# A change to a kernel

A Trainium2 kernel in Tile for eight cores. Each change is traced through the code before it is run; then its result is given, and at the end why.

## The inputs

From the reference program:

~~~python
D_MODEL = 4096
BATCH = 1
SEQ = 256
DEPTH = 1
CHUNK = 64
LEFT_CHUNKS = 8
BAND = LEFT_CHUNKS + 1
ATT_WIDTH = D_MODEL // 2
CONV_WIDTH = D_MODEL - ATT_WIDTH
N_HEADS = 16
HEAD_DIM = ATT_WIDTH // N_HEADS
MAX_REL = 256
CONV_K = 31
PLE_DIM = 256
EPS = 1e-6
NEG_INF = -1e30
IN_COLS = 4 * ATT_WIDTH + 3 * CONV_WIDTH
kernel_name = "hymba_chunked_attn_conformer_conv_block"
_drawn_inputs = setup_float32
def setup_float32(seed: int = 0) -> dict:
    key = jax.random.key(0)
    ks = jax.random.split(key, 20)
    n = jax.random.normal
    f = jnp.float32
    return {
        "x": n(ks[0], (BATCH, SEQ, D_MODEL), f),
        "p": n(ks[1], (DEPTH, BATCH, SEQ, PLE_DIM), f),
        "norm_in_g": 1.0 + 0.05 * n(ks[2], (DEPTH, D_MODEL), f),
        "w_in": n(ks[3], (DEPTH, D_MODEL, IN_COLS), f) * D_MODEL ** -0.5,
        "rel_table": 0.1 * n(ks[4], (DEPTH, N_HEADS, 2 * MAX_REL + 1), f),
        "w_dw": n(ks[5], (DEPTH, CONV_K, CONV_WIDTH), f) * CONV_K ** -0.5,
        "b_dw": 0.02 * n(ks[6], (DEPTH, CONV_WIDTH), f),
        "conv_ln_g": 1.0 + 0.05 * n(ks[7], (DEPTH, CONV_WIDTH), f),
        "conv_ln_b": 0.02 * n(ks[8], (DEPTH, CONV_WIDTH), f),
        "w_pw": n(ks[9], (DEPTH, CONV_WIDTH, CONV_WIDTH), f) * CONV_WIDTH ** -0.5,
        "b_pw": 0.02 * n(ks[10], (DEPTH, CONV_WIDTH), f),
        "attn_out_g": 1.0 + 0.05 * n(ks[11], (DEPTH, ATT_WIDTH), f),
        "conv_out_g": 1.0 + 0.05 * n(ks[12], (DEPTH, CONV_WIDTH), f),
        "w_out": n(ks[13], (DEPTH, D_MODEL, D_MODEL), f) * D_MODEL ** -0.5,
        "ple_norm_g": 1.0 + 0.05 * n(ks[14], (DEPTH, D_MODEL), f),
        "w_ple_gate": n(ks[15], (DEPTH, D_MODEL, D_MODEL), f) * D_MODEL ** -0.5,
        "b_ple_gate": 0.02 * n(ks[16], (DEPTH, D_MODEL), f),
        "w_ple": n(ks[17], (DEPTH, PLE_DIM, D_MODEL), f) * PLE_DIM ** -0.5,
        "final_g": 1.0 + 0.05 * n(ks[18], (D_MODEL,), f),
    }
def setup_float32(seed=0):
    import zlib
    import numpy as np
    out = dict(_drawn_inputs(seed))
    spreads = {}
    factors = {'b_dw': 3.814,
     'conv_ln_g': 2.827,
     'conv_ln_b': 8.0,
     'b_pw': 5.087,
     'attn_out_g': 3.434,
     'conv_out_g': 3.451,
     'ple_norm_g': 27.21,
     'b_ple_gate': 64.0}
    for name, (base, spread) in spreads.items():
        noise = np.random.default_rng([zlib.crc32(name.encode()), seed]).standard_normal(out[name].shape)
        drawn = base * np.exp(spread * noise) if base else spread * noise
        out[name] = __import__('jax').numpy.asarray(drawn.astype(out[name].dtype))
    for name, factor in factors.items():
        out[name] = (out[name] * factor).astype(out[name].dtype)
    return out
def setup_inputs():
    return {k: jnp.asarray(v).astype(jnp.bfloat16) for k, v in setup_float32(0).items()}
~~~

## The kernel

This version passes the check below.

~~~python
import concourse.bass as bass
import concourse.tile as tile
from concourse import mybir
from concourse.kernels.custom_comms.operand import DstId, remote_transfer
from concourse.libnrt import PhysicalAddress, get_dma_mask_from_physical, logical_to_physical_core_id
from concourse.masks import make_identity
BF = mybir.dt.bfloat16
F32 = mybir.dt.float32
AF = mybir.ActivationFunctionType
ALU = mybir.AluOpType
AX = mybir.AxisListType
ENG = mybir.EngineType
CORES = ("core_a", "core_b", "hbm")
EPS = 1e-6
NEG = -1e30
def input_shard_spec():
    return {
        "rel_table": (None, CORES, None),
        "w_dw": (None, None, CORES),
        "b_dw": (None, CORES),
        "conv_ln_g": (None, CORES),
        "conv_ln_b": (None, CORES),
        "w_pw": (None, None, CORES),
        "b_pw": (None, CORES),
        "attn_out_g": (None, CORES),
        "conv_out_g": (None, CORES),
        "w_out": (None, None, CORES),
        "ple_norm_g": (None, CORES),
        "w_ple_gate": (None, None, CORES),
        "b_ple_gate": (None, CORES),
        "w_ple": (None, None, CORES),
        "final_g": (CORES,),
    }
def kernel(tc: tile.TileContext, ins: dict, outs: list) -> None:
    nc = tc.nc
    out = outs[0]
    with (
        tc.sbuf_pool(name="const", bufs=1) as cp,
        tc.sbuf_pool(name="wgt", bufs=1) as wp,
        tc.sbuf_pool(name="work", bufs=1) as sb,
        tc.psum_pool(name="ps", bufs=1) as pp,
    ):
        _body(tc, nc, ins, out, cp, wp, sb, pp)
def _body(tc, nc, ins, out, cp, wp, sb, pp):
    x = ins["x"][0]
    w_in = ins["w_in"][0]
    pid = nc.sync.partition_id()
    def ct(shape, dt, name):
        return cp.tile(shape, dt, name=name, tag=name)
    def wt(shape, dt, name, tag=None, bufs=1):
        return sb.tile(shape, dt, name=name, tag=tag or name, bufs=bufs)
    def acc(name):
        return pp.tile([128, 512], F32, name=name, tag="acc", bufs=5)
    def trp(shape, dt, name):
        return pp.tile(shape, dt, name=name, tag="tr", bufs=3)
    def wchunk(shape, name):
        return wp.tile(shape, BF, name=name, tag="w", bufs=19)
    st_all = ct([128, 8, 4], F32, "st_all")
    s_full = ct([128, 8, 514], BF, "s_all")
    s_all = s_full[:, :, 0:512]
    ya_all = ct([128, 8, 516], BF, "ya_all")
    yc_all = ct([128, 8, 516], BF, "yc_all")
    h1_all = ct([128, 8, 514], BF, "h1_all")
    h_all = [s_full, h1_all]
    o_all = [ya_all[:], yc_all[:]]
    with (
        tc.manual_schedule(engines={ENG.PE, ENG.SP, ENG.DVE, ENG.Activation, ENG.Pool}),
        tc.collective(
            replica_groups=[list(range(8))],
            shared_outs=[t[:] for t in (st_all, s_full, ya_all, yc_all, h1_all)],
            sems=9,
        ) as cc,
    ):
        def exchange(i, dst, src):
            inc = cc.remote_dma_broadcast_einops(
                dst[:].bitcast(mybir.dt.uint16) if dst.dtype == BF else dst[:], src[:].bitcast(mybir.dt.uint16) if src.dtype == BF else src[:], remote_sem=cc.sems[i], repeat="R p f -> S p R f"
            )
            cc.wait_inc(cc.sems[i], inc, acquire=[dst[:]])
        vec0 = ct([32, 128], BF, "vec0")
        nc.scalar.dma_start(out=vec0[:], in_=ins["norm_in_g"][0].rearrange("(a b) -> a b", b=128))
        warm = ct([128, 512], BF, "warm")
        nc.vector.memset(warm[:], 0.0)
        wps = acc("warm_ps")
        for _ in range(6):
            nc.tensor.matmul(wps[:], lhsT=warm[:, 0:128], rhs=warm[:], start=True, stop=True)
        ident = ct([128, 128], BF, "ident")
        make_identity(nc, ident[:])
        xs, wa = [], []
        def load_g1(ci):
            xc = wt([128, 2, 512], BF, f"xs{ci}", "xs", 4)
            nc.sync.dma_start(out=xc[:], in_=x[:, ci * 512:(ci + 1) * 512].rearrange("(t p) k -> p t k", p=128))
            xs.append(xc)
            wc = wchunk([128, 4, 512], f"wa{ci}")
            for g in range(2):
                src = w_in[ci * 512:(ci + 1) * 512, bass.ds(pid * 256 + (8192 + 2048 * g), 256)]
                nc.sync.dma_start(out=wc[:, :, g * 256:(g + 1) * 256], in_=src.rearrange("(c p) n -> p c n", p=128))
            wa.append(wc)
        for ci in range(8):
            load_g1(ci)
        identf = ct([128, 128], F32, "identf")
        make_identity(nc, identf[:])
        antid = ct([128, 128], BF, "antid")
        nc.gpsimd.memset(antid[:], 0.0)
        nc.gpsimd.affine_select(out=antid[:], in_=antid[:], compare_op=ALU.not_equal, fill=1.0,
                                base=-127, pattern=[[1, 128]], channel_multiplier=1)
        onesf = ct([128, 128], F32, "onesf")
        nc.vector.memset(onesf[:], 1.0)
        onesb = ct([128, 1], BF, "onesb")
        nc.vector.memset(onesb[:], 1.0)
        mhalf = ct([128, 2], F32, "mhalf")
        nc.vector.memset(mhalf[:], -0.5)
        vec1 = ct([78, 128], BF, "vec1")
        nc.gpsimd.dma_start(out=vec1[0:62, :], in_=ins["w_dw"][0].rearrange("k (j p) -> (k j) p", p=128))
        row = 62
        vrow = {}
        for nm in ("b_dw", "conv_ln_g", "conv_ln_b", "b_pw", "attn_out_g", "conv_out_g", "ple_norm_g"):
            n = ins[nm].shape[1] // 128
            nc.gpsimd.dma_start(out=vec1[row:row + n, :], in_=ins[nm][0].rearrange("(a b) -> a b", b=128))
            vrow[nm] = row
            row += n
        hank = [ct([128, 256], BF, f"hank{h}") for h in range(2)]
        for h in range(2):
            base = ins["rel_table"][0, h:h + 1, 129:385]
            ap = bass.AP(base.tensor, base.offset, [[1, 128], [1, 256]])
            nc.gpsimd.dma_start(out=hank[h][:], in_=ap)
            nc.gpsimd.memset(hank[h][0:64, 0:64], NEG)
        p_sb = ct([128, 2, 256], BF, "p_sb")
        nc.gpsimd.dma_start(out=p_sb[:], in_=ins["p"][0, 0].rearrange("(t p) k -> p t k", p=128))
        b_bc = ct([128, 512], BF, "b_bc")
        nc.gpsimd.dma_start(out=b_bc[:], in_=ins["b_ple_gate"][0:1, :].broadcast_to([128, 512]))
        gf_bc = ct([128, 512], BF, "gf_bc")
        nc.gpsimd.dma_start(out=gf_bc[:], in_=ins["final_g"][:].unsqueeze(0).broadcast_to([128, 512]))
        def gate_dma(dma, behind):
            if behind is not None:
                tc.add_manual_dep(dma.ins, behind.ins.name, mybir.DependencyInfo(mybir.DependencyClass.Sync, mybir.DependencyReason.DATA),
                                  reason="the exchange goes first")
        def load_in(name, base, behind=None):
            tiles = []
            for c in range(4):
                t = wchunk([128, 8, 256], f"{name}{c}")
                src = w_in[c * 1024:(c + 1) * 1024, bass.ds(pid * 256 + base, 256)]
                gate_dma(nc.sync.dma_start(out=t[:], in_=src.rearrange("(c p) n -> p c n", p=128)), behind if c == 0 else None)
                tiles.append(t)
            return lambda kt: tiles[kt // 8][:, kt % 8, :]
        def load_512(name, w, cs, behind=None):
            for c in cs:
                t = wchunk([128, 4, 512], f"{name}{c}")
                gate_dma(nc.sync.dma_start(out=t[:], in_=w[c * 512:(c + 1) * 512, :].rearrange("(c p) n -> p c n", p=128)), behind if c == cs[0] else None)
                big[name].append(t)
        big = {"wo": [], "wg": []}
        wo = lambda kt: big["wo"][kt // 4][:, kt % 4, :]
        wg = lambda kt: big["wg"][kt // 4][:, kt % 4, :]
        wq = load_in("wq", 0)
        wk = load_in("wk", 2048)
        wv = load_in("wv", 4096)
        wza = load_in("wza", 6144)
        gin_ps = trp([128, 32], BF, "gin_ps")
        nc.tensor.transpose(gin_ps[:], vec0[:], ident[0:32, 0:32])
        gin = ct([128, 32], F32, "gin")
        nc.vector.tensor_copy(gin[:], gin_ps[:])
        xT = [ct([128, 256], BF, f"xT{k}") for k in range(32)]
        ssq = ct([128, 2, 8], F32, "ssq")
        def xpose(kt):
            ci, q = kt // 4, kt % 4
            tp = trp([128, 256], BF, f"xtp{kt}")
            for t in range(2):
                nc.tensor.transpose(tp[:, t * 128:(t + 1) * 128], xs[ci][:, t, q * 128:(q + 1) * 128], ident[:])
            nc.vector.tensor_scalar(out=xT[kt][:], in0=tp[:], scalar1=gin[:, kt:kt + 1], scalar2=None, op0=ALU.mult)
            if q == 0:
                for t in range(2):
                    jk = wt([128, 512], BF, f"sqj{kt}_{t}", "sqj", 2)
                    nc.scalar.activation(jk[:], xs[ci][:, t, :], AF.Square, accum_out=ssq[:, t, ci:ci + 1])
        def rsqrt_cols(name, ssum, n, width=2):
            ms = wt([128, width], F32, name + "_ms")
            nc.vector.tensor_scalar(out=ms[:], in0=ssum, scalar1=1.0 / n, scalar2=EPS, op0=ALU.mult, op1=ALU.add)
            r = wt([128, width], F32, name)
            nc.gpsimd.tensor_tensor(out=r[:], in0=ms[:], in1=mhalf[:, 0:width], op=ALU.pow)
            return r
        ag = [acc(f"ag{i}") for i in range(4)]
        for kt in range(34):
            if kt < 32:
                xpose(kt)
            if kt == 31:
                sx = wt([128, 2], F32, "sx")
                nc.vector.tensor_reduce(out=sx[:], in_=ssq[:], axis=AX.X, op=ALU.add)
                rx = rsqrt_cols("rx", sx[:], 4096)
                dgx = wt([128, 256], F32, "dgx")
                for t in range(2):
                    nc.vector.tensor_scalar(out=dgx[:, t * 128:(t + 1) * 128], in0=identf[:], scalar1=rx[:, t:t + 1], scalar2=None, op0=ALU.mult)
            k = kt - 2
            if k >= 0:
                for i in range(4):
                    nc.tensor.matmul(ag[i][:, 0:256], lhsT=wa[k // 4][:, k % 4, i * 128:(i + 1) * 128], rhs=xT[k][:],
                                     start=(k == 0), stop=(k == 31))
        rb_ps = trp([128, 256], F32, "rb_ps")
        nc.tensor.matmul(rb_ps[:], lhsT=onesf[:], rhs=dgx[:], start=True, stop=True)
        rb = ct([128, 256], F32, "rb")
        nc.vector.tensor_copy(rb[:], rb_ps[:])
        vec_ps = trp([128, 78], BF, "vec_ps")
        nc.tensor.transpose(vec_ps[:], vec1[:], ident[0:78, 0:78])
        vec = ct([128, 78], F32, "vec")
        nc.vector.tensor_copy(vec[:], vec_ps[:])
        hv = ct([128, 4], F32, "hv")
        r0 = vrow["conv_ln_g"]
        nc.vector.tensor_scalar(out=hv[:], in0=vec[:, r0:r0 + 4], scalar1=0.5, scalar2=None, op0=ALU.mult)
        def vcol(nm, j):
            return vec[:, vrow[nm] + j:vrow[nm] + j + 1]
        upad = ct([128, 2, 286], F32, "upad")
        nc.gpsimd.memset(upad[:, :, 0:30], 0.0)
        for j in (1, 0):
            gh = wt([128, 256], F32, f"gh{j}", "f1", 5)
            nc.vector.scalar_tensor_tensor(out=gh[:], in0=ag[2 + j][:, 0:256], scalar=0.5, in1=rb[:], op0=ALU.mult, op1=ALU.mult)
            th = wt([128, 256], F32, f"gth{j}", "th", 2)
            nc.scalar.activation(th[:], gh[:], AF.Tanh)
            ah = wt([128, 256], F32, f"ah{j}", "f1", 5)
            nc.vector.scalar_tensor_tensor(out=ah[:], in0=ag[j][:, 0:256], scalar=0.5, in1=rb[:], op0=ALU.mult, op1=ALU.mult)
            nc.vector.scalar_tensor_tensor(out=upad[:, j, 30:286], in0=th[:], scalar=1.0, in1=ah[:], op0=ALU.add, op1=ALU.mult)
        cacc = ct([128, 2, 256], F32, "cacc")
        cpool = ct([128, 256], F32, "cpool")
        ub = ct([128, 2, 256], BF, "ub")
        usq = ct([128, 2, 256], BF, "usq")
        cextra = ct([128, 256], F32, "cextra")
        cpool2 = ct([128, 256], F32, "cpool2")
        chains = [(0, cacc[:, 0, :], list(range(16))), (1, cacc[:, 1, :], list(range(11))), (0, cextra[:], list(range(16, 31)))]
        taps = []
        for i in range(16):
            for j, dst, ks in chains:
                if i < len(ks):
                    taps.append((j, dst, ks[i], i == 0))
        def run_taps(n):
            for j, dst, k, first in [taps.pop(0) for _ in range(min(n, len(taps)))]:
                src = upad[:, j, k:k + 256]
                w = vec[:, 2 * k + j:2 * k + j + 1]
                if k == 0:
                    nc.vector.tensor_scalar(out=dst, in0=src, scalar1=w, scalar2=vcol("b_dw", j), op0=ALU.mult, op1=ALU.add)
                elif first:
                    nc.vector.tensor_scalar(out=dst, in0=src, scalar1=w, scalar2=None, op0=ALU.mult)
                else:
                    nc.vector.scalar_tensor_tensor(out=dst, in0=src, scalar=w, in1=dst, op0=ALU.mult, op1=ALU.add)
        for k in range(11, 31):
            dst = cpool2 if k % 2 else cpool
            pr = dst if k < 13 else wt([128, 256], F32, f"pr{k}", "pr", 3)
            nc.scalar.activation(pr[:], upad[:, 1, k:k + 256], AF.Copy, scale=vec[:, 2 * k + 1:2 * k + 2])
            if k >= 13:
                nc.gpsimd.tensor_tensor(out=dst[:], in0=dst[:], in1=pr[:], op=ALU.add)
        nc.gpsimd.tensor_tensor(out=cpool[:], in0=cpool[:], in1=cpool2[:], op=ALU.add)
        run_taps(5)
        def proj_T(name, w, j):
            ps = acc(name)
            for kt in range(32):
                nc.tensor.matmul(ps[:, 0:256], lhsT=w(kt)[:, j * 128:(j + 1) * 128], rhs=xT[kt][:], start=(kt == 0), stop=(kt == 31))
            return ps
        qT, kT, v = [], [], []
        for j in range(2):
            ps = proj_T(f"q{j}", wq, j)
            t = ct([128, 256], BF, f"qT{j}")
            nc.vector.scalar_tensor_tensor(out=t[:], in0=ps[:, 0:256], scalar=128 ** -0.5, in1=rb[:], op0=ALU.mult, op1=ALU.mult)
            qT.append(t)
            run_taps(11)
        for j in range(2):
            ps = proj_T(f"k{j}", wk, j)
            t = ct([128, 256], BF, f"kT{j}")
            nc.vector.tensor_tensor(out=t[:], in0=ps[:, 0:256], in1=rb[:], op=ALU.mult)
            kT.append(t)
            run_taps(11)
        run_taps(100)
        nc.gpsimd.tensor_tensor(out=cacc[:, 1, :], in0=cacc[:, 1, :], in1=cpool[:], op=ALU.add)
        nc.scalar.copy(ub[:, 1, :], cacc[:, 1, :])
        nc.scalar.activation(usq[:, 1, :], cacc[:, 1, :], AF.Square)
        nc.vector.tensor_tensor(out=cacc[:, 0, :], in0=cacc[:, 0, :], in1=cextra[:], op=ALU.add)
        nc.vector.tensor_copy(ub[:, 0, :], cacc[:, 0, :])
        nc.scalar.activation(usq[:, 0, :], cacc[:, 0, :], AF.Square)
        def v_mm(t, ps, kts):
            for kt in kts:
                nc.tensor.matmul(ps[:, 0:256], lhsT=xT[kt][:, t * 128:(t + 1) * 128], rhs=wv(kt), start=(kt == 0), stop=(kt == 31))
        def v_out(t, ps):
            vt = ct([128, 256], BF, f"v{t}")
            nc.scalar.activation(vt[:], ps[:, 0:256], AF.Copy, scale=rx[:, t:t + 1])
            v.append(vt)
        vps = [acc("v0"), acc("v1")]
        v_mm(0, vps[0], range(32))
        v_mm(1, vps[1], range(12))
        st_ps = trp([128, 4], F32, "st_ps")
        for t in range(2):
            for i, src in enumerate((ub, usq)):
                for j in range(2):
                    nc.tensor.matmul(st_ps[:, 2 * i + t:2 * i + t + 1], lhsT=src[:, j, t * 128:(t + 1) * 128], rhs=onesb[:],
                                     start=(j == 0), stop=(j == 1))
        st = ct([128, 4], F32, "st")
        stcopy = nc.vector.tensor_copy(st[:], st_ps[:])
        exchange(0, st_all, st)
        wzc = load_in("wzc", 12288, behind=stcopy)
        wpw_t = []
        for c in range(2):
            t = wchunk([128, 8, 256], f"wpw{c}")
            nc.sync.dma_start(out=t[:], in_=ins["w_pw"][0, c * 1024:(c + 1) * 1024, :].rearrange("(c p) n -> p c n", p=128))
            wpw_t.append(t)
        wpw = lambda kt: wpw_t[kt // 8][:, kt % 8, :]
        v_mm(1, vps[1], range(12, 32))
        v_out(0, vps[0])
        v_out(1, vps[1])
        pT_ps = trp([128, 512], BF, "pT_ps")
        for c in range(2):
            for t in range(2):
                nc.tensor.transpose(pT_ps[:, c * 256 + t * 128:c * 256 + (t + 1) * 128], p_sb[:, t, c * 128:(c + 1) * 128], ident[:])
        pT = ct([128, 512], BF, "pT")
        nc.scalar.copy(pT[:], pT_ps[:])
        tot = wt([128, 4], F32, "lntot")
        nc.vector.tensor_reduce(out=tot[:], in_=st_all[:].rearrange("p r c -> p c r"), axis=AX.X, op=ALU.add)
        mean = wt([128, 2], F32, "lnmean")
        nc.vector.tensor_scalar(out=mean[:], in0=tot[:, 0:2], scalar1=1.0 / 2048, scalar2=None, op0=ALU.mult)
        nmsq = wt([128, 2], F32, "lnnmsq")
        nc.vector.scalar_tensor_tensor(out=nmsq[:], in0=mean[:], scalar=-2048.0, in1=mean[:], op0=ALU.mult, op1=ALU.mult)
        vs = wt([128, 2], F32, "lnvs")
        nc.vector.tensor_tensor(out=vs[:], in0=tot[:, 2:4], in1=nmsq[:], op=ALU.add)
        nc.vector.tensor_scalar(out=vs[:], in0=vs[:], scalar1=0.0, scalar2=None, op0=ALU.max)
        rl = rsqrt_cols("rl", vs[:], 2048)
        nmr = wt([128, 2], F32, "lnnmr")
        nc.vector.scalar_tensor_tensor(out=nmr[:], in0=mean[:], scalar=-1.0, in1=rl[:], op0=ALU.mult, op1=ALU.mult)
        dgl = wt([128, 512], F32, "dgl")
        for t in range(2):
            nc.vector.tensor_scalar(out=dgl[:, t * 128:(t + 1) * 128], in0=identf[:], scalar1=rl[:, t:t + 1], scalar2=None, op0=ALU.mult)
            nc.vector.tensor_scalar(out=dgl[:, 256 + t * 128:256 + (t + 1) * 128], in0=identf[:], scalar1=nmr[:, t:t + 1], scalar2=None, op0=ALU.mult)
        P, sps, nms = {}, {}, {}
        for h in range(2):
            for t in range(2):
                n = 128 * (t + 1)
                sp = acc(f"s{h}{t}")
                nc.tensor.matmul(sp[:, 0:n], lhsT=qT[h][:, t * 128:(t + 1) * 128], rhs=kT[h][:, 0:n], start=True, stop=False)
                if t == 1:
                    nc.tensor.matmul(sp[:, 0:128], lhsT=hank[h][:, 128:256], rhs=antid[:], start=False, stop=False)
                nc.tensor.matmul(sp[:, n - 128:n], lhsT=hank[h][:, 0:128], rhs=antid[:], start=False, stop=True)
                nm = wt([128, 1], F32, f"nm{h}{t}", "nm", 4)
                nc.vector.tensor_reduce(out=nm[:], in_=sp[:, 0:n], axis=AX.X, op=ALU.max, negate=True)
                sps[h, t], nms[h, t] = sp, nm
        def softmax(h):
            for t in range(2):
                n = 128 * (t + 1)
                pe = wt([128, 256], BF, f"pe{h}{t}", "pe", 4)
                sm = wt([128, 1], F32, f"sm{h}{t}", "sm", 4)
                nc.scalar.activation(pe[:, 0:n], sps[h, t][:, 0:n], AF.Exp, bias=nms[h, t][:], accum_out=sm[:])
                rs = wt([128, 1], F32, f"rs{h}{t}", "rs", 4)
                nc.vector.reciprocal(rs[:], sm[:])
                pn = wt([128, 256], BF, f"pn{h}{t}", "pn", 4)
                nc.vector.tensor_scalar(out=pn[:, 0:n], in0=pe[:, 0:n], scalar1=rs[:], scalar2=None, op0=ALU.mult)
                P[h, t] = pn
        def gated_z(name, w, j, g):
            ps = proj_T(f"{name}{j}", w, j)
            zh = wt([128, 256], F32, f"{name}zh{j}", "f1", 5)
            nc.vector.scalar_tensor_tensor(out=zh[:], in0=ps[:, 0:256], scalar=0.5, in1=rb[:], op0=ALU.mult, op1=ALU.mult)
            th = wt([128, 256], F32, f"{name}th{j}", "th", 2)
            nc.scalar.activation(th[:], zh[:], AF.Tanh)
            zg = wt([128, 256], F32, f"{name}zg{j}", "f1", 5)
            nc.vector.tensor_scalar(out=zg[:], in0=zh[:], scalar1=vcol(g, j), scalar2=None, op0=ALU.mult)
            z = ct([128, 256], F32, f"{name}z{j}")
            nc.vector.scalar_tensor_tensor(out=z[:], in0=th[:], scalar=1.0, in1=zg[:], op0=ALU.add, op1=ALU.mult)
            return z
        def out_message(name, pairs, dst_all, slot, z, bias):
            msg = ct([128, 516], BF, f"msg_{name}")
            sq = wt([128, 512], BF, f"sq_{name}")
            for j, ps in enumerate(pairs):
                cs = slice(j * 256, (j + 1) * 256)
                if bias is None:
                    nc.scalar.activation(sq[:, cs], ps[:, 0:256], AF.Square)
                    nc.vector.tensor_tensor(out=msg[:, cs], in0=ps[:, 0:256], in1=z[j][:], op=ALU.mult)
                else:
                    nc.scalar.activation(sq[:, cs], ps[:, 0:256], AF.Square, bias=vcol(bias, j))
                    nc.vector.scalar_tensor_tensor(out=msg[:, cs], in0=ps[:, 0:256], scalar=vcol(bias, j), in1=z[j][:], op0=ALU.add, op1=ALU.mult)
            return msg, sq
        def send_message(name, msg, sq, dst_all, slot):
            sp = trp([128, 2], F32, f"sps_{name}")
            for t in range(2):
                for j in range(2):
                    nc.tensor.matmul(sp[:, t:t + 1], lhsT=sq[:, j * 256 + t * 128:j * 256 + (t + 1) * 128], rhs=onesb[:],
                                     start=(j == 0), stop=(j == 1))
            done = nc.vector.tensor_copy(msg[:, 512:516].bitcast(F32), sp[:])
            exchange(slot, dst_all, msg)
            return done
        softmax(0)
        softmax(1)
        za = [gated_z("za", wza, 0, "attn_out_g")]
        ln_ps = trp([128, 512], F32, "ln_ps")
        nc.tensor.matmul(ln_ps[:], lhsT=onesf[:], rhs=dgl[:], start=True, stop=True)
        s_loc = ct([128, 512], BF, "s_loc")
        for j in range(2):
            un = wt([128, 256], F32, f"un{j}", "f1", 5)
            nc.vector.tensor_tensor(out=un[:], in0=cacc[:, j, :], in1=ln_ps[:, 0:256], op=ALU.mult)
            un2 = wt([128, 256], F32, f"uns{j}", "f1", 5)
            nc.vector.tensor_tensor(out=un2[:], in0=un[:], in1=ln_ps[:, 256:512], op=ALU.add)
            vh = wt([128, 256], F32, f"vh{j}", "f1", 5)
            nc.vector.tensor_scalar(out=vh[:], in0=un2[:], scalar1=hv[:, j:j + 1], scalar2=hv[:, 2 + j:3 + j], op0=ALU.mult, op1=ALU.add)
            th = wt([128, 256], F32, f"lth{j}", "th", 2)
            nc.scalar.activation(th[:], vh[:], AF.Tanh)
            sdone = nc.vector.scalar_tensor_tensor(out=s_loc[:, j * 256:(j + 1) * 256], in0=th[:], scalar=1.0, in1=vh[:], op0=ALU.add, op1=ALU.mult)
        exchange(1, s_all, s_loc)
        load_512("wo", ins["w_out"][0], range(8), behind=sdone)
        wple = ct([128, 2, 512], BF, "wple")
        nc.sync.dma_start(out=wple[:], in_=ins["w_ple"][0].rearrange("(c p) n -> p c n", p=128))
        xloc = ct([128, 2, 512], BF, "xloc")
        nc.sync.dma_start(out=xloc[:], in_=x[:, bass.ds(pid * 512, 512)].rearrange("(t p) k -> p t k", p=128))
        load_512("wg", ins["w_ple_gate"][0], range(1))
        PT = {}
        for h in range(2):
            tp = trp([128, 384], BF, f"ptp{h}")
            nc.tensor.transpose(tp[:, 0:128], P[h, 0][:, 0:128], ident[:])
            nc.tensor.transpose(tp[:, 128:256], P[h, 1][:, 0:128], ident[:])
            nc.tensor.transpose(tp[:, 256:384], P[h, 1][:, 128:256], ident[:])
            t_ = wt([128, 384], BF, f"pt{h}", "pt", 2)
            nc.scalar.copy(t_[:], tp[:])
            PT[h] = t_
        za.append(gated_z("za", wza, 1, "attn_out_g"))
        O = []
        for h in range(2):
            ps = acc(f"o{h}")
            vh_ = [v[k][:, h * 128:(h + 1) * 128] for k in range(2)]
            nc.tensor.matmul(ps[:, 0:128], lhsT=vh_[0], rhs=PT[h][:, 0:128], start=True, stop=True)
            nc.tensor.matmul(ps[:, 128:256], lhsT=vh_[0], rhs=PT[h][:, 128:256], start=True, stop=False)
            nc.tensor.matmul(ps[:, 128:256], lhsT=vh_[1], rhs=PT[h][:, 256:384], start=False, stop=True)
            O.append(ps)
        amsg, asq = out_message("a", O, ya_all, 2, za, None)
        zc = [gated_z("zc", wzc, 0, "conv_out_g")]
        send_message("a", amsg, asq, ya_all, 2)
        zc.append(gated_z("zc", wzc, 1, "conv_out_g"))
        C = []
        for j in range(2):
            ps = acc(f"pw{j}")
            for kt in range(16):
                nc.tensor.matmul(ps[:, 0:256], lhsT=wpw(kt)[:, j * 128:(j + 1) * 128], rhs=s_all[:, kt // 2, (kt % 2) * 256:(kt % 2 + 1) * 256],
                                 start=(kt == 0), stop=(kt == 15))
            C.append(ps)
        cmsg, csq = out_message("c", C, yc_all, 3, zc, "b_pw")
        def out_proj(name, src, t, k0, ps=None, kts=range(16)):
            ps = ps or acc(name)
            for kt in kts:
                o = (kt % 2) * 256 + t * 128
                nc.tensor.matmul(ps[:], lhsT=src[:, kt // 2, o:o + 128], rhs=wo(k0 + kt), start=(kt == 0), stop=(kt == 15))
            return ps
        def msg_rstd(name, src):
            s = wt([128, 2], F32, name + "_s")
            nc.vector.tensor_reduce(out=s[:], in_=src[:, :, 512:516].bitcast(F32).rearrange("p r c -> p c r"), axis=AX.X, op=ALU.add)
            return rsqrt_cols(name, s[:], 2048)
        ra = msg_rstd("ra", ya_all)
        PA0 = out_proj("pa0", ya_all, 0, 0, kts=range(4))
        cdone = send_message("c", cmsg, csq, yc_all, 3)
        load_512("wg", ins["w_ple_gate"][0], range(1, 8), behind=cdone)
        out_proj("pa0", ya_all, 0, 0, PA0, range(4, 16))
        PA1 = out_proj("pa1", ya_all, 1, 0, kts=range(6))
        rc = msg_rstd("rc", yc_all)
        hb, hmsg = [], []
        def h_first(t, PA):
            t1 = wt([128, 512], F32, f"h1_{t}", "big", 4)
            nc.vector.scalar_tensor_tensor(out=t1[:], in0=PA[:], scalar=ra[:, t:t + 1], in1=xloc[:, t, :], op0=ALU.mult, op1=ALU.add)
            return t1
        def h_second(t, PC, t1):
            b = ct([128, 512], BF, f"hb{t}")
            nc.vector.scalar_tensor_tensor(out=b[:], in0=PC[:], scalar=rc[:, t:t + 1], in1=t1[:], op0=ALU.mult, op1=ALU.add)
            hb.append(b)
            m = ct([128, 514], BF, f"hmsg{t}")
            jk = wt([128, 512], BF, f"hj{t}", "sqj", 2)
            nc.scalar.activation(jk[:], b[:], AF.Square, accum_out=m[:, 512:514].bitcast(F32))
            hmsg.append(m)
        def h_send(t):
            tp = trp([128, 512], BF, f"htp{t}")
            for j in range(4):
                cs = slice(j * 128, (j + 1) * 128)
                nc.tensor.transpose(tp[:, cs], hb[t][:, cs], ident[:])
            for j in range(4):
                cs = slice(j * 128, (j + 1) * 128)
                nc.vector.tensor_scalar(out=hmsg[t][:, cs], in0=tp[:, cs], scalar1=vcol("ple_norm_g", j), scalar2=None, op0=ALU.mult)
            exchange(4 + t, h_all[t], hmsg[t])
        t10 = h_first(0, PA0)
        PC0 = out_proj("pc0", yc_all, 0, 16)
        h_second(0, PC0, t10)
        out_proj("pa1", ya_all, 1, 0, PA1, range(6, 16))
        t11 = h_first(1, PA1)
        h_send(0)
        PC1 = out_proj("pc1", yc_all, 1, 16)
        h_second(1, PC1, t11)
        ple = []
        for t in range(2):
            ps = acc(f"ple{t}")
            for c in range(2):
                nc.tensor.matmul(ps[:], lhsT=pT[:, c * 256 + t * 128:c * 256 + (t + 1) * 128], rhs=wple[:, c, :], start=(c == 0), stop=(c == 1))
            e = ct([128, 512], F32, f"ple{t}")
            nc.scalar.activation(e[:], ps[:], AF.Copy, scale=0.5)
            ple.append(e)
        def gate_mm(t, c, ps, kts):
            for kt in kts:
                j = kt % 4
                nc.tensor.matmul(ps[:, 0:256], lhsT=h_all[t][:, kt // 4, j * 128:(j + 1) * 128], rhs=wg(kt)[:, c * 256:(c + 1) * 256],
                                 start=(kt == 0), stop=(kt == 31))
        def rh_of(t):
            s = wt([128, 1], F32, f"rh{t}_s")
            nc.vector.tensor_reduce(out=s[:], in_=h_all[t][:, :, 512:514].bitcast(F32).rearrange("p r c -> p c r"), axis=AX.X, op=ALU.add)
            return rsqrt_cols(f"rh{t}", s[:], 4096, 1)
        omsg = [ct([128, 516], BF, f"omsg{t}") for t in range(2)]
        def gate(t, c, ps, rh):
            cs = slice(c * 256, (c + 1) * 256)
            n = f"{t}{c}"
            gp = wt([128, 256], F32, f"gp{n}", "f1", 5)
            nc.vector.scalar_tensor_tensor(out=gp[:], in0=ps[:, 0:256], scalar=rh[:], in1=b_bc[:, cs], op0=ALU.mult, op1=ALU.add)
            th = wt([128, 256], F32, f"gt{n}", "th", 2)
            nc.scalar.activation(th[:], gp[:], AF.Tanh, scale=0.5)
            t2 = wt([128, 256], F32, f"t2{n}", "f1", 5)
            nc.vector.scalar_tensor_tensor(out=t2[:], in0=th[:], scalar=1.0, in1=ple[t][:, cs], op0=ALU.add, op1=ALU.mult)
            h2 = wt([128, 256], F32, f"h2{n}", "f1", 5)
            nc.vector.tensor_tensor(out=h2[:], in0=t2[:], in1=hb[t][:, cs], op=ALU.add)
            m = omsg[t]
            jk = wt([128, 512], BF, f"oj{n}", "sqj", 2)
            nc.scalar.activation(jk[:, 0:256], h2[:], AF.Square, accum_out=m[:, 512 + 2 * c:514 + 2 * c].bitcast(F32))
            nc.vector.tensor_tensor(out=m[:, cs], in0=h2[:], in1=gf_bc[:, cs], op=ALU.mult)
        def send_out(t, lo, hi, slot):
            dst, src = o_all[t].bitcast(mybir.dt.uint16), omsg[t][:].bitcast(mybir.dt.uint16)
            for arm in tc.SwitchCoreId([ENG.Pool], n=256):
                me = arm.logical % 8
                chip = [logical_to_physical_core_id(arm.logical - me + r, arm.node_id_4 & 1, trn_type="TRN2") for r in range(8)]
                to = PhysicalAddress.from_phys(chip[0])
                cc.remote_dma_fused([remote_transfer(
                    dst_ids=[DstId(rid=to.rid, pnc=to.pnc)], dma_engine_mask=get_dma_mask_from_physical(chip[me], chip[0]),
                    remote_sem=cc.sems[slot].sem, src=src[:, lo:hi], dst=dst[:, me, lo:hi])])
                if me == 0:
                    arrivals = sum(bin(get_dma_mask_from_physical(c, chip[0])).count("1") for c in chip)
                    cc.wait_inc(cc.sems[slot], arrivals, acquire=[o_all[t][:, :, lo:hi]])
        def finish(t, pieces):
            s = wt([128, 1], F32, f"rf{t}_s")
            nc.vector.tensor_reduce(out=s[:], in_=o_all[t][:, :, 512:516].bitcast(F32), axis=AX.XY, op=ALU.add)
            rf = rsqrt_cols(f"rf{t}", s[:], 4096, 1)
            obs = [wchunk([128, 4, 512], f"ob{t}_{i}") for i in range(2)]
            for q in range(4):
                rs_ = slice(q * 2, q * 2 + 2)
                os_ = slice((q % 2) * 2, (q % 2) * 2 + 2)
                dst, src = obs[q // 2][:, os_, :], o_all[t][:, rs_, 0:512]
                if pieces[q] == "v":
                    nc.vector.tensor_scalar(out=dst, in0=src, scalar1=rf[:], scalar2=None, op0=ALU.mult)
                else:
                    nc.scalar.activation(dst, src, AF.Copy, scale=rf[:])
                nc.sync.dma_start(out=out[0, t * 128:(t + 1) * 128, q * 1024:(q + 1) * 1024], in_=dst)
        G0 = [acc("g00"), acc("g01")]
        gate_mm(0, 0, G0[0], range(0, 20))
        h_send(1)
        rh0 = rh_of(0)
        gate_mm(0, 0, G0[0], range(20, 32))
        gate(0, 0, G0[0], rh0)
        rh1 = rh_of(1)
        gate_mm(0, 1, G0[1], range(32))
        gate(0, 1, G0[1], rh0)
        send_out(0, 0, 516, 6)
        G1 = [acc("g10"), acc("g11")]
        gate_mm(1, 0, G1[0], range(32))
        finish(0, "vava")
        gate(1, 0, G1[0], rh1)
        send_out(1, 0, 256, 7)
        gate_mm(1, 1, G1[1], range(32))
        gate(1, 1, G1[1], rh1)
        send_out(1, 256, 516, 8)
        finish(1, "vava")
~~~

## The check

Each version is built for the chip and then run in the instruction-level simulator with its race detector on. The run must end, and the outputs must be finite and agree with the reference within bounds. A version can fail by a data race, a semaphore race, a deadlock, NaN or inf, wrong values, a read of memory that it has not written, or a refusal by the build. The simulator fills memory that was never written with NaN and refuses most reads of bytes that still belong to an earlier tile. Tile gives a tile its slot at its first write; tiles of one tag take their slots in the order in which the code first writes them, while other ready work may be reordered; a deadlock over slots is found when the kernel is built. The race detector takes semaphore waits and drains, with what follows from them, as order. Queue order serves between TensorE's matmuls and transposes, except in the row-tile case below; on another engine it does not order a compute instruction's write after an earlier compute instruction's read, whatever the distance. It also counts as data races, when nothing orders them, two engines on one PSUM bank and 32-partition quadrant, reads included; two matmuls from different row tiles of one tiling mode into one bank and quadrant; and two Pool instructions in which different Q7 cores both read or both write the same 16 partitions, the cores being counted from each operand's start partition. A wait on an engine's compute instruction covers its earlier compute instructions. Most reads of SBUF or PSUM bytes last written under another tensor's name are refused, padding included.

## Change 1, to the kernel above

~~~diff
--- before.py
+++ after.py
@@ -58,16 +58,18 @@
     st_all = ct([128, 8, 4], F32, "st_all")
     s_full = ct([128, 8, 514], BF, "s_all")
     s_all = s_full[:, :, 0:512]
-    ya_all = ct([128, 8, 516], BF, "ya_all")
-    yc_all = ct([128, 8, 516], BF, "yc_all")
+    ya_full = ct([128, 8, 518], BF, "ya_all")
+    ya_all = ya_full[:, :, 0:516]
+    yc_full = ct([128, 8, 518], BF, "yc_all")
+    yc_all = yc_full[:, :, 0:516]
     h1_all = ct([128, 8, 514], BF, "h1_all")
     h_all = [s_full, h1_all]
-    o_all = [ya_all[:], yc_all[:]]
+    o_all = [ya_full[:], yc_full[:]]
     with (
         tc.manual_schedule(engines={ENG.PE, ENG.SP, ENG.DVE, ENG.Activation, ENG.Pool}),
         tc.collective(
             replica_groups=[list(range(8))],
-            shared_outs=[t[:] for t in (st_all, s_full, ya_all, yc_all, h1_all)],
+            shared_outs=[t[:] for t in (st_all, s_full, ya_full, yc_full, h1_all)],
             sems=9,
         ) as cc,
     ):
@@ -86,17 +88,24 @@
         ident = ct([128, 128], BF, "ident")
         make_identity(nc, ident[:])
         xs, wa = [], []
-        def load_g1(ci):
+        def load_x(ci):
             xc = wt([128, 2, 512], BF, f"xs{ci}", "xs", 4)
-            nc.sync.dma_start(out=xc[:], in_=x[:, ci * 512:(ci + 1) * 512].rearrange("(t p) k -> p t k", p=128))
+            for lo, hi in ((0, 256), (256, 512)) if ci == 0 else ((0, 512),):
+                nc.sync.dma_start(out=xc[:, :, lo:hi], in_=x[:, ci * 512 + lo:ci * 512 + hi].rearrange("(t p) k -> p t k", p=128))
             xs.append(xc)
+        def load_wa(ci):
             wc = wchunk([128, 4, 512], f"wa{ci}")
             for g in range(2):
                 src = w_in[ci * 512:(ci + 1) * 512, bass.ds(pid * 256 + (8192 + 2048 * g), 256)]
                 nc.sync.dma_start(out=wc[:, :, g * 256:(g + 1) * 256], in_=src.rearrange("(c p) n -> p c n", p=128))
             wa.append(wc)
-        for ci in range(8):
-            load_g1(ci)
+        load_x(0)
+        load_x(1)
+        load_wa(0)
+        load_wa(1)
+        for ci in range(2, 8):
+            load_x(ci)
+            load_wa(ci)
         identf = ct([128, 128], F32, "identf")
         make_identity(nc, identf[:])
         antid = ct([128, 128], BF, "antid")
@@ -296,6 +305,7 @@
             nc.sync.dma_start(out=t[:], in_=ins["w_pw"][0, c * 1024:(c + 1) * 1024, :].rearrange("(c p) n -> p c n", p=128))
             wpw_t.append(t)
         wpw = lambda kt: wpw_t[kt // 8][:, kt % 8, :]
+        load_512("wo", ins["w_out"][0], range(2))
         v_mm(1, vps[1], range(12, 32))
         v_out(0, vps[0])
         v_out(1, vps[1])
@@ -393,12 +403,7 @@
             nc.scalar.activation(th[:], vh[:], AF.Tanh)
             sdone = nc.vector.scalar_tensor_tensor(out=s_loc[:, j * 256:(j + 1) * 256], in0=th[:], scalar=1.0, in1=vh[:], op0=ALU.add, op1=ALU.mult)
         exchange(1, s_all, s_loc)
-        load_512("wo", ins["w_out"][0], range(8), behind=sdone)
-        wple = ct([128, 2, 512], BF, "wple")
-        nc.sync.dma_start(out=wple[:], in_=ins["w_ple"][0].rearrange("(c p) n -> p c n", p=128))
-        xloc = ct([128, 2, 512], BF, "xloc")
-        nc.sync.dma_start(out=xloc[:], in_=x[:, bass.ds(pid * 512, 512)].rearrange("(t p) k -> p t k", p=128))
-        load_512("wg", ins["w_ple_gate"][0], range(1))
+        load_512("wo", ins["w_out"][0], range(2, 4), behind=sdone)
         PT = {}
         for h in range(2):
             tp = trp([128, 384], BF, f"ptp{h}")
@@ -419,7 +424,11 @@
             O.append(ps)
         amsg, asq = out_message("a", O, ya_all, 2, za, None)
         zc = [gated_z("zc", wzc, 0, "conv_out_g")]
-        send_message("a", amsg, asq, ya_all, 2)
+        adone = send_message("a", amsg, asq, ya_all, 2)
+        load_512("wo", ins["w_out"][0], range(4, 5), behind=adone)
+        xloc = ct([128, 2, 512], BF, "xloc")
+        nc.sync.dma_start(out=xloc[:], in_=x[:, bass.ds(pid * 512, 512)].rearrange("(t p) k -> p t k", p=128))
+        load_512("wo", ins["w_out"][0], range(5, 7))
         zc.append(gated_z("zc", wzc, 1, "conv_out_g"))
         C = []
         for j in range(2):
@@ -442,7 +451,10 @@
         ra = msg_rstd("ra", ya_all)
         PA0 = out_proj("pa0", ya_all, 0, 0, kts=range(4))
         cdone = send_message("c", cmsg, csq, yc_all, 3)
-        load_512("wg", ins["w_ple_gate"][0], range(1, 8), behind=cdone)
+        load_512("wo", ins["w_out"][0], range(7, 8), behind=cdone)
+        wple = ct([128, 2, 512], BF, "wple")
+        nc.sync.dma_start(out=wple[:], in_=ins["w_ple"][0].rearrange("(c p) n -> p c n", p=128))
+        load_512("wg", ins["w_ple_gate"][0], range(6))
         out_proj("pa0", ya_all, 0, 0, PA0, range(4, 16))
         PA1 = out_proj("pa1", ya_all, 1, 0, kts=range(6))
         rc = msg_rstd("rc", yc_all)
@@ -466,14 +478,16 @@
                 nc.tensor.transpose(tp[:, cs], hb[t][:, cs], ident[:])
             for j in range(4):
                 cs = slice(j * 128, (j + 1) * 128)
-                nc.vector.tensor_scalar(out=hmsg[t][:, cs], in0=tp[:, cs], scalar1=vcol("ple_norm_g", j), scalar2=None, op0=ALU.mult)
+                last = nc.vector.tensor_scalar(out=hmsg[t][:, cs], in0=tp[:, cs], scalar1=vcol("ple_norm_g", j), scalar2=None, op0=ALU.mult)
             exchange(4 + t, h_all[t], hmsg[t])
+            return last
         t10 = h_first(0, PA0)
         PC0 = out_proj("pc0", yc_all, 0, 16)
         h_second(0, PC0, t10)
         out_proj("pa1", ya_all, 1, 0, PA1, range(6, 16))
         t11 = h_first(1, PA1)
-        h_send(0)
+        hdone = h_send(0)
+        load_512("wg", ins["w_ple_gate"][0], range(6, 8), behind=hdone)
         PC1 = out_proj("pc1", yc_all, 1, 16)
         h_second(1, PC1, t11)
         ple = []
@@ -484,31 +498,33 @@
             e = ct([128, 512], F32, f"ple{t}")
             nc.scalar.activation(e[:], ps[:], AF.Copy, scale=0.5)
             ple.append(e)
-        def gate_mm(t, c, ps, kts):
+        def gate_mm(t, cs, ps, kts):
             for kt in kts:
                 j = kt % 4
-                nc.tensor.matmul(ps[:, 0:256], lhsT=h_all[t][:, kt // 4, j * 128:(j + 1) * 128], rhs=wg(kt)[:, c * 256:(c + 1) * 256],
+                nc.tensor.matmul(ps[:, 0:cs.stop - cs.start], lhsT=h_all[t][:, kt // 4, j * 128:(j + 1) * 128], rhs=wg(kt)[:, cs],
                                  start=(kt == 0), stop=(kt == 31))
         def rh_of(t):
             s = wt([128, 1], F32, f"rh{t}_s")
             nc.vector.tensor_reduce(out=s[:], in_=h_all[t][:, :, 512:514].bitcast(F32).rearrange("p r c -> p c r"), axis=AX.X, op=ALU.add)
             return rsqrt_cols(f"rh{t}", s[:], 4096, 1)
-        omsg = [ct([128, 516], BF, f"omsg{t}") for t in range(2)]
+        omsg = [ct([128, 518], BF, f"omsg{t}") for t in range(2)]
+        cols = [[slice(0, 256), slice(256, 512)], [slice(0, 256), slice(256, 384), slice(384, 512)]]
         def gate(t, c, ps, rh):
-            cs = slice(c * 256, (c + 1) * 256)
+            cs = cols[t][c]
+            w = cs.stop - cs.start
             n = f"{t}{c}"
             gp = wt([128, 256], F32, f"gp{n}", "f1", 5)
-            nc.vector.scalar_tensor_tensor(out=gp[:], in0=ps[:, 0:256], scalar=rh[:], in1=b_bc[:, cs], op0=ALU.mult, op1=ALU.add)
+            nc.vector.scalar_tensor_tensor(out=gp[:, 0:w], in0=ps[:, 0:w], scalar=rh[:], in1=b_bc[:, cs], op0=ALU.mult, op1=ALU.add)
             th = wt([128, 256], F32, f"gt{n}", "th", 2)
-            nc.scalar.activation(th[:], gp[:], AF.Tanh, scale=0.5)
+            nc.scalar.activation(th[:, 0:w], gp[:, 0:w], AF.Tanh, scale=0.5)
             t2 = wt([128, 256], F32, f"t2{n}", "f1", 5)
-            nc.vector.scalar_tensor_tensor(out=t2[:], in0=th[:], scalar=1.0, in1=ple[t][:, cs], op0=ALU.add, op1=ALU.mult)
+            nc.vector.scalar_tensor_tensor(out=t2[:, 0:w], in0=th[:, 0:w], scalar=1.0, in1=ple[t][:, cs], op0=ALU.add, op1=ALU.mult)
             h2 = wt([128, 256], F32, f"h2{n}", "f1", 5)
-            nc.vector.tensor_tensor(out=h2[:], in0=t2[:], in1=hb[t][:, cs], op=ALU.add)
+            nc.vector.tensor_tensor(out=h2[:, 0:w], in0=t2[:, 0:w], in1=hb[t][:, cs], op=ALU.add)
             m = omsg[t]
             jk = wt([128, 512], BF, f"oj{n}", "sqj", 2)
-            nc.scalar.activation(jk[:, 0:256], h2[:], AF.Square, accum_out=m[:, 512 + 2 * c:514 + 2 * c].bitcast(F32))
-            nc.vector.tensor_tensor(out=m[:, cs], in0=h2[:], in1=gf_bc[:, cs], op=ALU.mult)
+            nc.scalar.activation(jk[:, 0:w], h2[:, 0:w], AF.Square, accum_out=m[:, 512 + 2 * c:514 + 2 * c].bitcast(F32))
+            return nc.vector.tensor_tensor(out=m[:, cs], in0=h2[:, 0:w], in1=gf_bc[:, cs], op=ALU.mult)
         def send_out(t, lo, hi, slot):
             dst, src = o_all[t].bitcast(mybir.dt.uint16), omsg[t][:].bitcast(mybir.dt.uint16)
             for arm in tc.SwitchCoreId([ENG.Pool], n=256):
@@ -521,36 +537,45 @@
                 if me == 0:
                     arrivals = sum(bin(get_dma_mask_from_physical(c, chip[0])).count("1") for c in chip)
                     cc.wait_inc(cc.sems[slot], arrivals, acquire=[o_all[t][:, :, lo:hi]])
-        def finish(t, pieces):
+        def final_rstd(t):
             s = wt([128, 1], F32, f"rf{t}_s")
-            nc.vector.tensor_reduce(out=s[:], in_=o_all[t][:, :, 512:516].bitcast(F32), axis=AX.XY, op=ALU.add)
-            rf = rsqrt_cols(f"rf{t}", s[:], 4096, 1)
-            obs = [wchunk([128, 4, 512], f"ob{t}_{i}") for i in range(2)]
-            for q in range(4):
-                rs_ = slice(q * 2, q * 2 + 2)
-                os_ = slice((q % 2) * 2, (q % 2) * 2 + 2)
-                dst, src = obs[q // 2][:, os_, :], o_all[t][:, rs_, 0:512]
-                if pieces[q] == "v":
-                    nc.vector.tensor_scalar(out=dst, in0=src, scalar1=rf[:], scalar2=None, op0=ALU.mult)
-                else:
-                    nc.scalar.activation(dst, src, AF.Copy, scale=rf[:])
-                nc.sync.dma_start(out=out[0, t * 128:(t + 1) * 128, q * 1024:(q + 1) * 1024], in_=dst)
+            nc.vector.tensor_reduce(out=s[:], in_=o_all[t][:, :, 512:512 + 2 * len(cols[t])].bitcast(F32), axis=AX.XY, op=ALU.add)
+            return rsqrt_cols(f"rf{t}", s[:], 4096, 1)
+        def final_store(t, rf, eng, r0, nr, behind=None):
+            ob = wchunk([128, 4, 512], f"ob{t}_{r0}")
+            dst, src = ob[:, 0:nr, :], o_all[t][:, r0:r0 + nr, 0:512]
+            if eng == "a":
+                nc.scalar.activation(dst, src, AF.Copy, scale=rf[:])
+            else:
+                (nc.vector if eng == "v" else nc.gpsimd).tensor_scalar(out=dst, in0=src, scalar1=rf[:], scalar2=None, op0=ALU.mult)
+            gate_dma(nc.sync.dma_start(out=out[0, t * 128:(t + 1) * 128, r0 * 512:(r0 + nr) * 512], in_=dst), behind)
         G0 = [acc("g00"), acc("g01")]
-        gate_mm(0, 0, G0[0], range(0, 20))
+        gate_mm(0, cols[0][0], G0[0], range(0, 20))
         h_send(1)
         rh0 = rh_of(0)
-        gate_mm(0, 0, G0[0], range(20, 32))
+        gate_mm(0, cols[0][0], G0[0], range(20, 32))
         gate(0, 0, G0[0], rh0)
         rh1 = rh_of(1)
-        gate_mm(0, 1, G0[1], range(32))
+        gate_mm(0, cols[0][1], G0[1], range(32))
         gate(0, 1, G0[1], rh0)
         send_out(0, 0, 516, 6)
-        G1 = [acc("g10"), acc("g11")]
-        gate_mm(1, 0, G1[0], range(32))
-        finish(0, "vava")
+        G1 = [acc(f"g1{c}") for c in range(3)]
+        gate_mm(1, cols[1][0], G1[0], range(32))
         gate(1, 0, G1[0], rh1)
         send_out(1, 0, 256, 7)
-        gate_mm(1, 1, G1[1], range(32))
+        rf0 = final_rstd(0)
+        final_store(0, rf0, "v", 0, 2)
+        final_store(0, rf0, "a", 2, 2)
+        gate_mm(1, cols[1][1], G1[1], range(32))
         gate(1, 1, G1[1], rh1)
-        send_out(1, 256, 516, 8)
-        finish(1, "vava")
+        gate_mm(1, cols[1][2], G1[2], range(32))
+        odone = gate(1, 2, G1[2], rh1)
+        send_out(1, 256, 518, 8)
+        final_store(0, rf0, "v", 4, 2, odone)
+        final_store(0, rf0, "a", 6, 2)
+        rf1 = final_rstd(1)
+        final_store(1, rf1, "v", 0, 1)
+        final_store(1, rf1, "v", 1, 2)
+        final_store(1, rf1, "a", 3, 2)
+        final_store(1, rf1, "v", 5, 2)
+        final_store(1, rf1, "v", 7, 1)
~~~

### Trace

1. Hunks in order.
- Buffers: `ya_full`/`yc_full` become [128,8,518], with `ya_all`/`yc_all` as 0:516 views. `o_all` and `shared_outs` take the full tiles.
- `load_g1` is split into `load_x` and `load_wa`. x0 comes in two halves, and x1 goes ahead of wa0.
- `load_512("wo", …, range(2))` moves to before the second part of v.
- wo 2-3 sit behind `sdone`; wple, xloc and wg0 leave that place.
- wo4 sits behind `adone`, then xloc, then wo 5-6.
- wo7 sits behind `cdone`, then wple, then wg 0-5.
- `h_send` returns `last`; wg 6-7 sit behind `hdone`.
- `gate_mm` and `gate` take column slices. Row half 1 has three pieces (256,128,128) and `omsg` is 518 wide.
- `finish` is split into `final_rstd` and `final_store`. Stores of half 0 are interleaved with half 1, and tag "w" gets nine output tiles instead of four.

2. Views. `exchange(2, ya_all, msg)` does `dst[:].bitcast(uint16)` and `dst.dtype` on an access pattern, not a tile. Is that the form `s_all = s_full[:, :, 0:512]` already has in `exchange(1, s_all, s_loc)`? Yes: a row of 512 kept in a pitch of 514. Here it is 516 kept in a pitch of 518. The message is [128,516] and each destination row is 516 wide, so the shapes agree. `msg_rstd` reads `src[:, :, 512:516].bitcast(F32)`: the pitch of 518 bf16 is 1036 bytes, or 259 words, and the offset 1024 bytes is a multiple of 4. The Trainium skill's SBUF page asks for a start at a multiple of the element size, and that holds.

3. Are columns 516:518 ever read unwritten? `final_rstd(t)` reads `512:512 + 2*len(cols[t])`. For t=0 that is 512:516, filled by `send_out(0, 0, 516, 6)` from omsg[0], whose 512:514 and 514:516 are written by gate(0,0) and gate(0,1). Columns 516:518 of ya_full and omsg[0] have no reader. For t=1 it is 512:518. gate(1,0) writes omsg[1] 512:514, gate(1,1) 514:516, gate(1,2) 516:518, and `send_out(1, 256, 518, 8)` carries 256:518. Data columns 0:256 go with slot 7 and 256:512 with slot 8. Every byte read has a writer under the same name, and `acquire` covers `lo:hi`.

4. Partial sums: 256+128+128 = 512 columns in three accumulators, 8 cores × 3 values reduced with axis XY, divided by 4096. The sum is complete.

5. Front loads. SP order: x0 (two DMAs of [128,2,256], covering 0:512), x1, wa0, wa1, x2, wa2, x3, wa3, x4. x4 needs the slot of xs0 (4 buffers). The last readers of xs0 are the transposes at kt=3 and the Square at kt=0. PE by then has done matmul k=0 at kt=2, which needs wa0, issued before x4. There is no cycle. x7 needs xs3, last read by transposes at kt=15, after k=12 at kt=14 which uses wa3, issued before x4.

6. Tag "w", 19 slots, in first-write order: wa 0-7, wq 8-11, wk 12-15, wv 16-19, wza 20-23, wzc 24-27, wpw 28-29, wo 30-37, wg 38-45, ob 46-54. Tile n takes the place of n−19.
- wo0 (30) follows wq3 (11) and wo1 (31) follows wk0 (12): both read before v begins.
- wo2, wo3, wo4 follow wk1, wk2, wk3.
- wo5 (35) follows wv0 (16), finished by `v_mm(1, vps[1], range(12))`, ahead in code.
- wo7 (37) follows wv2; wg0 (38) wv3; wg1 to wg4 (39-42) wza; these finish with za 1.
- wg5 (43) follows wzc0, and wg6, wg7 follow wzc1, wzc2; these finish with zc 1.
- ob 46 follows wzc3; 47, 48 follow wpw; 49 to 54 follow wo0 to wo5, read by the output projections long before.
Each of these releases stands earlier in the code than its claim, so these slots give no deadlock.

7. SP order against the gates. wo4 waits for `adone`: it needs O, PT, za and, ahead of it on DVE, zc 0, whose wzc was loaded behind `stcopy`. None of these stands behind wo4 on SP. wo7 waits for `cdone`: on PE ahead of it are pw (wpw, s_all) and `PA0` kts 0-3, which reads wo0 only. PA0 and PA1 use chunks 0-3 and PC0 uses chunks 4-7; all are before or at wo7. xloc is issued before wo5, so `h_first` has it. wg6 waits for `hdone`: transposes of hb0, after PC0 and PA1, none of which need wg. wple precedes wg0 on SP. `gate_mm(0, …, range(0, 20))` uses chunks 0-4, and kt 24-31 use chunks 6-7, issued after hdone with nothing circular. List order in `big["wo"]` is 0,1,2,3,4,5,6,7 and in `big["wg"]` 0-5,6,7, so the index maps hold.

8. PSUM: "acc" 5 banks plus "tr" 3 make 8. New tile g12. Order pa0, pa1, pc0, pc1, ple0, ple1, g00, g01, g10, g11, g12: g12 takes the bank of ple1, read by the ACT copy long before. gate(1,1) reads g11 while PE writes g12: a different bank, so no collision. Each group starts with kt==0 in its own bank.

9. Work tiles: gp, th, t2, h2 and jk are written 0:w and read 0:w, so the 128-wide pieces read no unwritten tail. Names carry n = "12", unique, and the rotating tags only get one more round.

10. Does the moved slot 7 land on live data? It writes yc_full 0:256 remotely. The sender has passed gate(1,0), which needs h1 from every core. Each core's h1 message follows its PC1 matmuls (through h_second and the transposes) and its rc reduction, used by that h_second. So the readers of yc_all are finished. Slot 6 into ya_full needs h0 from all; PA1 precedes the h0 transposes on PE, and the Trainium skill's TensorE page says matmuls complete in program order. ra feeds h_first(0). Closed.

11. Final part. `rf0` waits on slot 6 from all cores, and no core's slot 6 send depends on another's store. DVE's first final_store stands before gate(1,1) and may delay it, but not for ever. Pool: rf0's pow comes after send 7, which waits on gate(1,0), earlier on DVE. The store of rows 4-6 waits for `odone`; odone uses PE, ACT and DVE work with nothing later on SP. gate(1,1) and gate(1,2) write omsg[1] outside 0:256 while slot 7 reads it: disjoint.

12. Coverage of stores: t=0 rows 0-2, 2-4, 4-6, 6-8; t=1 rows 0-1, 1-3, 3-5, 5-7, 7-8. With nr=1, dst is [128,1,512] against out [128,512], the same kind of contiguous merge as [128,2,512] against 1024. The "g" arm is never called. Space grows by some tens of bytes per partition in the two receive tiles; negligible.

13. Weighing: no fault found. The riskiest new access is the three-value statistic read at 512:518 of yc_full, closed by `send_out(1, 256, 518, 8)` with its `acquire` over the same columns. The next is the regrouped SP queue, closed by the order in step 7. The forecast is a pass.

Verdict before the run: it passes the check (chance of passing: 88 in 100).

### Result

The version read memory that it had not written, or went out of bounds.

~~~text
concourse.bass_interp.WorkerFailure: Worker process crashed during simulation: 2 (exit code 1), 3 (exit code 1), 4 (exit code 1), 5 (exit code 1), 6 (exit code 1), 7 (exit code 1), 8 (exit code 1)
Worker 2 raised RuntimeError: Attempt to read data for sbuf tensor yc_all_111 (id: 9) accessed memory that's partially uninitialized
(The other workers' errors are in this exception's `raised`, and on stderr.)
~~~

## Trying a fix

The message says that worker 2 read the tensor yc_all partly unwritten; workers 2 to 8 crashed and worker 1 is not listed. `send_out` has one destination, `chip[0]`, so on the other seven cores slots 7 and 8 never arrive. Those cores still run `final_rstd(1)`. Before the change it read columns 512:516 there, stale but written by exchange 3. With three pieces, 512:518 is read, and exchange 3 fills only 0:516, so 516:518 has no writer off core 0. Step 3 took the sender's columns for arrivals everywhere. The repair can define 516:518 of `yc_full` on each core before any slot 8 send. An early memset does so and keeps the three-value message. `ya_full` needs none: `cols[0]` has two pieces.

~~~diff
--- before.py
+++ after.py
@@ -83,4 +83,5 @@
         warm = ct([128, 512], BF, "warm")
         nc.vector.memset(warm[:], 0.0)
+        nc.vector.memset(yc_full[:, :, 516:518], 0.0)
         wps = acc("warm_ps")
         for _ in range(6):
~~~

Every core then reads either zeros or, on core 0, the third sums in 516:518. The new risk is the memset racing with slot 8 writes into core 0. It precedes the copy into `st` on DVE, core 0's sends wait for later DVE work, and the peers reach slot 8 only after those messages, so it is ordered. Exchange 3 writes disjoint columns. No space is added. A later fault in the stores could still appear. Chance of passing: 87 in 100.

The patched version passed the check.

The pass confirms that defining columns 516:518 of `yc_full` is enough and that nothing later fails; it was not run on a chip. It does not show core 0's output changed. The patch only quiets the check: off core 0 the sum stays meaningless, as before. It gives up nothing of the change and adds one small DVE write. Adding the third sum into 514:516 in `omsg[1]` before sending would avoid the wider read.

## Why change 1 failed

The deciding rule, that a read needs bytes already written, comes from the check and the message. Before the change the reduction stopped at the columns that the earlier exchange had filled on every core.

On a chip, cores 1 to 7 would only spoil rows computed from data never gathered there, which the passing kernel also stores; core 0 is complete. Not run.

The trace in hindsight. Step 3 went wrong: "Every byte read has a writer under the same name, and `acquire` covers `lo:hi`." It treated `send_out` as a broadcast like `exchange`, without tracing its destination. The printed lines `DstId(rid=to.rid, pnc=to.pnc)` and `if me == 0:` were there to be followed. Running an arm with `me` = 1 would have shown that core's new columns untouched.

Step 10, "It writes yc_full 0:256 remotely", and step 11, "`rf0` waits on slot 6 from all cores", hold for core 0 only. So does step 4's "The sum is complete": on the other cores none of the 24 values arrive. Of the 24 words read there, 16 are left from exchange 3 and eight were never written. Step 13 named exactly the right access as riskiest and closed it with the line that leaves seven cores unwritten.

Step 3 was right that `final_rstd(0)` stops at 516, so `ya_full` needs no fill in the patched version either.

To carry over. When a receive buffer gains columns that only a gather to one core fills, trace a core that is not the destination: if it runs the same reads, its copy of the new columns needs a writer too.
